# A change to a kernel

A Trainium2 kernel in Tile. Each change is traced through the code before it is run; then its result is given, and at the end why.

## The inputs

From the reference program:

~~~python
D_MODEL = 1024
BATCH = 1
SEQ = 256
DEPTH = 2
RET_HEADS = 4
RET_QK_DIM = D_MODEL // RET_HEADS
RET_V_DIM = 2 * RET_QK_DIM
RET_QK_TOTAL = RET_HEADS * RET_QK_DIM
RET_V_TOTAL = RET_HEADS * RET_V_DIM
RET_IN_COLS = 2 * RET_QK_TOTAL + 2 * RET_V_TOTAL
RET_CHUNK = 128
ROPE_BASE = 10000.0
CONV_WIDTH = 3
D_FF = 7 * D_MODEL // 2
N_EXPERTS = 8
TOP_K = 2
NORM_EPS = 1e-6
kernel_name = "hybrid_retention_shortconv_moe"
_drawn_inputs = setup_inputs
def setup_inputs(seed: int = 0) -> dict:
    key = jax.random.key(seed)
    ks = jax.random.split(key, 24)
    def w(k, shape, fan_in):
        return jax.random.normal(k, shape, jnp.float32) * (fan_in ** -0.5)
    def gain(k):
        return 1.0 + 0.02 * jax.random.normal(k, (D_MODEL,), jnp.float32)
    return {
        "x": jax.random.normal(ks[0], (BATCH, SEQ, D_MODEL), jnp.float32),
        "norm_mix0": gain(ks[1]),
        "ret_w_in": w(ks[2], (D_MODEL, RET_IN_COLS), D_MODEL),
        "ret_w_out": w(ks[3], (RET_V_TOTAL, D_MODEL), RET_V_TOTAL),
        "norm_ffn0": gain(ks[4]),
        "ffn_w_gate": w(ks[5], (D_MODEL, D_FF), D_MODEL),
        "ffn_w_up": w(ks[6], (D_MODEL, D_FF), D_MODEL),
        "ffn_w_down": w(ks[7], (D_FF, D_MODEL), D_FF),
        "norm_mix1": gain(ks[8]),
        "conv_w_in": w(ks[9], (D_MODEL, 3 * D_MODEL), D_MODEL),
        "conv_w": w(ks[10], (CONV_WIDTH, D_MODEL), CONV_WIDTH),
        "conv_w_out": w(ks[11], (D_MODEL, D_MODEL), D_MODEL),
        "norm_ffn1": gain(ks[12]),
        "moe_router": w(ks[13], (D_MODEL, N_EXPERTS), D_MODEL),
        "moe_w_gate": w(ks[14], (N_EXPERTS, D_MODEL, D_FF), D_MODEL),
        "moe_w_up": w(ks[15], (N_EXPERTS, D_MODEL, D_FF), D_MODEL),
        "moe_w_down": w(ks[16], (N_EXPERTS, D_FF, D_MODEL), D_FF),
        "norm_final": gain(ks[17]),
    }
def setup_inputs(seed=0):
    import zlib
    import numpy as np
    out = dict(_drawn_inputs(seed))
    spreads = {}
    factors = {}
    for name, (base, spread) in spreads.items():
        noise = np.random.default_rng([zlib.crc32(name.encode()), seed]).standard_normal(out[name].shape)
        drawn = base * np.exp(spread * noise) if base else spread * noise
        out[name] = __import__('jax').numpy.asarray(drawn.astype(out[name].dtype))
    for name, factor in factors.items():
        out[name] = (out[name] * factor).astype(out[name].dtype)
    return out
~~~

## The kernel

This version passes the check below. Parts that the changes do not touch are left out, as marked.

~~~python
from contextlib import ExitStack
import numpy as np
import concourse.bass as bass
import concourse.tile as tile
from concourse import mybir
F32 = mybir.dt.float32
F32R = mybir.dt.float32r
I32 = mybir.dt.int32
BF16 = mybir.dt.bfloat16
AF = mybir.ActivationFunctionType
OP = mybir.AluOpType
AX = mybir.AxisListType
P = 128
S = 256
D = 1024
NE = 8
NU = 14
EPS = 1e-6
N_DENSE = 90
N_MOE = 3 * NU * NE
NPC = N_DENSE + N_MOE
# ... lines 22 to 34 stand in the diff
        order += [N_DENSE + 3 * s, N_DENSE + 3 * s + 1]
        if s:
            order.append(N_DENSE + 3 * (s - 1) + 2)
    order.append(N_DENSE + 3 * (NU * NE - 1) + 2)
    return order
class Trunk:
    def __init__(self, ctx, tc, w, x, gT, gfin, convw, router, cst, eoh, out):
        self.ctx, self.tc, self.nc = ctx, tc, tc.nc
        self.w, self.x, self.convw, self.gfin = w, x, convw, gfin
        self.router, self.cst, self.eoh, self.out, self.gT_dram = router, cst, eoh, out, gT
        self.order = consumption_order()
        pool = lambda name, bufs, **k: ctx.enter_context(tc.tile_pool(name=name, bufs=bufs, **k))
        self.rawp = pool("raw", R_BUFS)
        self.hp = pool("wh", H_BUFS)
        self.lp = pool("wl", L_BUFS)
        self.com = pool("common", 1)
        self.sm = pool("small", 4)
# ... lines 52 to 69 stand in the diff
        elif j == NPC - 1:
            cuts = LAST_CUTS
        for f in cuts:
# ... lines 73 to 102 stand in the diff
    def split(self, h, l, src, scale=None):
        nc = self.nc
        if scale is None:
            nc.scalar.activation(h, src, AF.Copy)
            nc.vector.tensor_tensor(l, src, h.bitcast(F32), op=OP.subtract)
        else:
            nc.scalar.activation(h, src, AF.Copy, scale=scale)
            nc.vector.scalar_tensor_tensor(l, src, scale, h.bitcast(F32), op0=OP.mult, op1=OP.subtract)
    def splits(self, parts):
        nc = self.nc
        for h, l, src, scale in parts:
            nc.scalar.activation(h, src, AF.Copy, scale=scale)
        for h, l, src, scale in parts:
            nc.vector.scalar_tensor_tensor(l, src, scale, h.bitcast(F32), op0=OP.mult, op1=OP.subtract)
    def setup(self):
# ... lines 118 to 120 left out
        self.gT = self.com.tile([P, 4, 8], F32, name="gT")
        self.mhalf = self.com.tile([P, 1], F32, name="mhalf")
        nc.vector.memset(self.mhalf, -0.5)
        self.junk = self.com.tile([P, 512], BF16, name="junk")
        self.zero = self.com.tile([P, 512], BF16, name="zero")
# ... lines 126 to 139 stand in the diff
            self.nc.tensor.matmul(p, self.zero[:, 0:P], self.zero, start=True, stop=True)
    def late_setup(self):
        nc = self.nc
# ... lines 143 to 146 left out
    def new_xT(self):
        return [self.com.tile([P, 8, 256], F32R, name="xT", bufs=3) for _ in range(2)]
    def powr(self, out, src):
        self.nc.gpsimd.tensor_tensor(out, src, self.mhalf, op=OP.pow)
    def stats(self, tb):
        nc = self.nc
        ss = self.sm.tile([P, 4], F32, name="ss")
        for hf in range(2):
            nc.scalar.activation(self.junk, self.h[:, tb, hf * 512:(hf + 1) * 512], AF.Square,
                                 accum_out=ss[:, hf:hf + 1])
        return self.rstd(ss)
    def rstd(self, ss):
        nc = self.nc
        nc.vector.tensor_tensor(ss[:, 2:3], ss[:, 0:1], ss[:, 1:2], op=OP.add)
        nc.vector.tensor_scalar(ss[:, 2:3], ss[:, 2:3], 1.0 / D, EPS, op0=OP.mult, op1=OP.add)
        r = self.sm.tile([P, 1], F32, name="rs")
        self.powr(r, ss[:, 2:3])
        return r
    def to_T(self, n, xT, gi):
        nc = self.nc
        tb, q = divmod(n, 2)
        p = self.ps().rearrange("p (k t) -> p k t", k=4)
        for k in range(4):
# ... lines 170 to 196 stand in the diff
            for k in range(2):
                kb = 2 * half + k
                self.mm(o[tb], x(0, kb, tb), WH[:, k], kb == 0, False)
                self.mm(o[tb], x(1, kb, tb), WH[:, k], False, False)
# ... lines 201 to 233 stand in the diff
        for p, r in zip(o, rs):
            sg = pool.tile([P, 256], F32, name="sg", bufs=len(o))
            nc.scalar.activation(sg, p[:, 0:256], AF.Silu, scale=r)
# ... lines 237 to 240 left out
    def hid_T(self, pool, hs):
        nc = self.nc
        ntb = len(hs)
        p = self.ps()[:, 0:ntb * 256].rearrange("p (k t) -> p k t", k=2)
        for tb in range(ntb):
            for k in range(2):
                nc.tensor.transpose(p[:, k, tb * P:(tb + 1) * P], hs[tb][:, k * P:(k + 1) * P], self.ident)
        hH = pool.tile([P, 2, ntb * P], F32R, name="hH", bufs=ntb)
        hL = pool.tile([P, 2, ntb * P], F32R, name="hL", bufs=ntb)
        self.split(hH, hL, p)
        return lambda a, k, tb: (hH, hL)[a][:, k, tb * P:(tb + 1) * P]
    def retention(self, base, rp, after):
# ... lines 253 to 260 stand in the diff
        rs, rsq = [], []
        def rotary(o, name):
            a = rp.tile([P, 2, 256], F32, name="tmp", bufs=2)
            b = rp.tile([P, 2, 256], F32, name="tmp", bufs=2)
# ... lines 265 to 270 left out
        def transpose_o(og):
            oT = self.com.tile([P, 2, 4, 256], F32R, name="xT", bufs=3)
            for tb in range(2):
                p = self.ps().rearrange("p (k t) -> p k t", k=4)
                for k in range(4):
                    nc.tensor.transpose(p[:, k], og[tb][:, k * P:(k + 1) * P], self.ident)
                f = (slice(None), slice(None), slice(tb * P, (tb + 1) * P))
                self.split(oT[:, 0][f], oT[:, 1][f], p)
            return [lambda a, k, tb, q=q: oT[:, a, 2 * q + k, tb * P:(tb + 1) * P] for q in range(2)]
        x = lambda a, kb, tb: xT[a][:, kb, tb * P:(tb + 1) * P]
# ... lines 281 to 295 stand in the diff
                    nc.vector.tensor_tensor(r2, r, r, op=OP.mult)
                    nc.vector.tensor_scalar(r2, r2, 1.0 / 512, None, op0=OP.mult)
                    rsq.append(r2)
                self.late_setup()
            else:
                vp = self.gate_up(at, x, 2)
# ... lines 302 to 312 left out
            if hd:
                oT = transpose_o(prev)
            sH = rp.tile([P, 384], F32R, name="sH")
            sL = rp.tile([P, 384], F32R, name="sL")
            def scores():
                sp = self.ps()
                for d in range(2):
# ... lines 320 to 326 stand in the diff
                self.split(sH, sL, sm)
            gps = self.gate_up(at, x, 2, scores)
            at += 2
            sgs = []
            for tb in range(2):
                sg = rp.tile([P, 512], F32, name="tmp", bufs=2)
# ... lines 333 to 335 left out
            for tb in range(2):
# ... lines 337 to 343 left out
                ss = self.sm.tile([P, 4], F32, name="ss")
                nc.scalar.activation(self.junk, o, AF.Square, accum_out=ss[:, 0:1])
                nc.vector.tensor_scalar(ss[:, 1:2], ss[:, 0:1], rsq[tb], EPS, op0=OP.mult, op1=OP.add)
                self.powr(ss[:, 2:3], ss[:, 1:2])
                nc.vector.tensor_tensor(ss[:, 3:4], ss[:, 2:3], rs[tb], op=OP.mult)
                og = rp.tile([P, 512], F32, name="og", bufs=2)
# ... lines 350 to 363 stand in the diff
        for u in range(NU):
            box = {}
            def mid():
                if hs is not None:
# ... lines 368 to 416 stand in the diff
                nc.vector.tensor_scalar(ys[:, j], u[:, j, 0:256], wc[:, cb, 0:1], None, op0=OP.mult)
                for i in (1, 2):
                    nc.vector.scalar_tensor_tensor(ys[:, j], u[:, j, i:i + 256], wc[:, cb, i:i + 1], ys[:, j],
                                                   op0=OP.mult, op1=OP.add)
# ... lines 421 to 436 stand in the diff
            self.tT = self.com.tile([P, 8, 256], F32, name="xT", bufs=3)
        tb, q = divmod(n, 2)
        p = self.ps().rearrange("p (k t) -> p k t", k=4)
# ... lines 440 to 469 stand in the diff
            c2 = mp.tile([P, 8, 8], F32, name="c2")
            rank = mp.tile([P, 8], F32, name="rank")
            nc.vector.tensor_tensor(c1, lo, le, op=OP.is_gt)
            nc.vector.tensor_tensor(c2, lo, le, op=OP.is_equal)
            nc.vector.tensor_tensor(c2, c2, tri, op=OP.mult)
# ... lines 475 to 515 stand in the diff
        def gates2():
            nc.vector.tensor_tensor(ex, ex, sel, op=OP.mult)
            nc.vector.tensor_reduce(mx, ex, axis=AX.X, op=OP.add)
# ... lines 519 to 526 left out
        def overflow2():
            p = self.ps()
            self.mm(p[:, 0:1], ones, fr, True, True)
# ... lines 530 to 548 stand in the diff
            for i in range(2):
                for tb in range(2):
                    self.mm(p[:, i:i + 1], t[:, tb, i], rs[tb], tb == 0, tb == 1)
            RS[pr] = mp.tile([P, 2], F32, name="rslot", bufs=2)
            return lambda: nc.vector.tensor_copy(RS[pr], p[:, 0:2])
        def slots(pr):
            t = PS[pr].bitcast(F32)
            p = self.ps()
# ... lines 557 to 563 stand in the diff
                for tb in range(2):
                    self.mm(pg[:, i:i + 1], t[:, tb, i], gts[:, tb, e:e + 1], tb == 0, tb == 1)
            GS[pr] = mp.tile([P, 2], F32, name="gs", bufs=2)
            def ev():
                nc.scalar.activation(PT[pr].rearrange("p e b t -> p (e b t)"), p, AF.Copy)
                nc.vector.tensor_copy(GS[pr], pg[:, 0:2])
# ... lines 570 to 592 stand in the diff
            e, u = divmod(s, NU)
            pr = e // 2
            todo = []
# ... lines 596 to 603 left out
            if e and u in (1, 3):
                todo.append(lambda: scale_y(e - 1, u // 2, accs[e - 1]))
            elif e and u in (2, 4):
# ... lines 607 to 616 stand in the diff
                    todo.append(gather(pr + 1, u - 6))
            return todo
        at = base
        hs = None
        for s in range(NU * NE):
            e, u = divmod(s, NU)
            box = {}
            def mid():
                if hs is not None:
                    box["T"] = self.hid_T(mp, hs)
                box["todo"] = extras(s)
            X = XP[e]
            if s == FALLBACK_AT:
                self.fallback(mp, pos, gts, rs, tH, tL, iota)
            o = self.gate_up(at, lambda a, kb, tb: X[:, kb, a], 1, mid)
            at += 2
# ... lines 633 to 667 stand in the diff
            accs[e] = [self.bank(), self.bank()]
        self.rows(at, T, [accs[e]], ((0, 0), (0, 1)), u == 0, u == NU - 1)
    def fallback(self, mp, pos, gts, rs, tH, tL, iota):
# ... lines 671 to 673 left out
        with tc.If(n > 0), tc.For_i(0, NE, 1) as e:
# ... lines 675 to 678 left out
            for i, src in enumerate((pos, gts)):
                m = mp.tile([P, 2, 8], F32, name="colm")
                nc.vector.tensor_tensor(m, src, oh, op=OP.mult)
                nc.vector.tensor_reduce(col[:, i], m, axis=AX.X, op=OP.add)
            nc.vector.tensor_scalar(col[:, 0], col[:, 0], -128.0, None, op0=OP.add)
# ... lines 684 to 690 stand in the diff
                for i, src in enumerate((tH, tL)):
                    for tb in range(2):
# ... lines 693 to 699 stand in the diff
            nc.vector.tensor_copy(oneT.rearrange("p a t -> p (a t)"), p[:, 0:256])
            pg = self.ps()
            for tb in range(2):
# ... lines 703 to 708 left out
            wt = self.com.tile([P, 2048], F32, name="xT", bufs=3)
            def piece(k):
                nc.sync.dma_start(wt, wm[bass.ds(e, 1), k].rearrange("a p c -> p (a c)"))
                return wt
            for u in range(NU):
                o = self.ps()
                for q in range(2):
# ... lines 716 to 724 stand in the diff
                    nc.tensor.transpose(p[:, k * P:(k + 1) * P], h[:, k * P:(k + 1) * P], self.ident)
                nc.vector.tensor_copy(hT, p[:, 0:256].rearrange("p (a t) -> p a t", a=2))
                t = piece(3 * u + 2).rearrange("p (k c) -> p k c", k=2)
                for k in range(2):
                    for hf in range(2):
                        self.mm(acc[hf], hT[:, k], t[:, k, hf * 512:(hf + 1) * 512],
# ... lines 731 to 737 stand in the diff
                    self.mm(p, oneT[:, tb], ys, True, True)
                    nc.vector.tensor_tensor(self.h[:, tb, f], self.h[:, tb, f], p, op=OP.add)
    def run(self):
        tc = self.tc
        self.setup()
# ... lines 743 to 760 stand in the diff
    t.run()
def constants():
# ... lines 763 to 771 left out
    for hd in range(4):
        lgam = np.log(1.0 - 2.0 ** (-5.0 - hd))
        at = C_MASK + hd * 384
        for jb, cols, o in ((0, i, 0), (1, i[:, P:], 256)):
# ... lines 776 to 785 left out
def pack(ret_w_in, ret_w_out, ffn_w_gate, ffn_w_up, ffn_w_down, conv_w_in, conv_w_out,
         moe_w_gate, moe_w_up, moe_w_down):
    w = np.empty((NPC, P, 2048), np.float32)
    n = [0]
# ... lines 790 to 801 stand in the diff
            for q in range(2):
                r = (hd - 1) * 512 + q * 256
                put(ret_w_out[r:r + 256], 2)
    def gate_up(g, u, k):
        for q in range(2):
            t = w[n[0]].reshape(P, 4, 2, 256)
            for i, m in enumerate((g, u)):
                t[:, :, i] = m[q * 512:(q + 1) * 512, k * 256:(k + 1) * 256].reshape(4, P, 256).transpose(1, 0, 2)
            n[0] += 1
    for u in range(NU + 1):
        if u < NU:
            gate_up(ffn_w_gate, ffn_w_up, u)
        if u:
# ... lines 815 to 821 stand in the diff
    for e in range(NE):
        for u in range(NU):
# ... lines 824 to 849 left out
~~~

## The check

Each version is built for the chip and then run in the instruction-level simulator with its race detector on. The run must end, and the outputs must be finite and agree with the reference within bounds. A version can fail by a data race, a semaphore race, a deadlock, NaN or inf, wrong values, a read of memory that it has not written, or a refusal by the build. The simulator fills memory that was never written with NaN and refuses most reads of bytes that still belong to an earlier tile. Tile gives a tile its slot at its first write; tiles of one tag take their slots in the order in which the code first writes them, while other ready work may be reordered; a deadlock over slots is found when the kernel is built.

## Change 1, to the kernel above

~~~diff
--- before.py
+++ after.py
@@ -22,13 +22,16 @@
 C_ID, C_COS, C_SIN, C_MASK = 0, 128, 384, 640
 C_IOTA, C_LT, C_ONES, C_TRI, C_E = 2176, 2304, 2432, 2560, 2624
 C_ALL = 2640
-R_BUFS = 13
+R_BUFS = 14
 H_BUFS = 4
 L_BUFS = 4
 LA = 2
-WARM = 3
+WARM = 6
+WARM0 = 8
+WARM2 = 3
+FILL = 0
 LAST_CUTS = [slice(c, c + 512) for c in (0, 1024, 512, 1536)]
-FALLBACK_AT = 7 * 14 + 6
+FALLBACK_AT = 7 * 14 + 10
 def consumption_order():
     order = list(range(N_DENSE))
     for s in range(NU * NE):
@@ -52,18 +55,23 @@
         self.accp = pool("acc", 4, space=bass.MemoryType.PSUM)
         self.psp = pool("ps", 4, space=bass.MemoryType.PSUM)
         self.raw, self.W = {}, {}
+        self.extra = set()
         self.n_dma = self.n_split = 0
+        self.la, self.limit = LA, 2 * NPC - 1
     def ps(self):
         return self.psp.tile([P, 512], F32, name="ps")
     def bank(self):
         return self.accp.tile([P, 512], F32, name="acc")
     def banks(self):
         return [[self.bank(), self.bank()] for _ in range(2)]
-    def dma_next(self):
+    def dma_next(self, t=None):
         j = self.n_dma
         if j >= NPC:
             return
-        t = self.rawp.tile([P, 2048], F32, name="raw")
+        if t is None:
+            t = self.rawp.tile([P, 2048], F32, name="raw")
+        else:
+            self.extra.add(j)
         cuts = [slice(0, 2048)]
         if j < 2:
             cuts = [slice(0, 1024), slice(1024, 2048)]
@@ -73,30 +81,41 @@
             self.nc.sync.dma_start(t[:, f], self.w[self.order[j]][:, f])
         self.raw[j] = t
         self.n_dma += 1
-    def split_next(self):
+    def split_next(self, later=None):
         n = self.n_split
         j, half = divmod(n, 2)
-        new = lambda: (self.hp.tile([P, 1024], F32R, name="wh"), self.lp.tile([P, 1024], F32R, name="wl"))
+        self.W[n] = h, l = self.hp.tile([P, 1024], F32R, name="wh"), self.lp.tile([P, 1024], F32R, name="wl")
+        self.n_split += 1
         if j == NPC - 1:
-            self.W[n], self.W[n + 1] = new(), new()
-            cuts = LAST_CUTS
-            self.n_split += 2
+            for i in range(2):
+                self.split_h(n, i)
+            return
+        r = self.raw[j][:, half * 1024:(half + 1) * 1024]
+        self.nc.scalar.activation(h, r, AF.Copy)
+        def rest(eng):
+            eng.tensor_tensor(l, r, h.bitcast(F32), op=OP.subtract)
+            if half and j not in self.extra:
+                self.dma_next()
+        if later is None:
+            rest(self.nc.vector)
         else:
-            self.W[n] = new()
-            cuts = [slice(half * 1024, (half + 1) * 1024)]
-            self.n_split += 1
-        for f in cuts:
-            h, l = self.W[2 * j + f.start // 1024]
-            o = slice(f.start % 1024, f.start % 1024 + f.stop - f.start)
-            r = self.raw[j][:, f]
-            self.nc.scalar.activation(h[:, o], r, AF.Copy)
-            self.nc.vector.tensor_tensor(l[:, o], r, h[:, o].bitcast(F32), op=OP.subtract)
-        if half:
-            self.dma_next()
+            later.append(rest)
+    def quarter(self, n, i):
+        f = slice(i * 512, (i + 1) * 512)
+        h, l = self.W[n]
+        return h[:, f], l[:, f], self.raw[NPC - 1][:, n % 2 * 1024:][:, f]
+    def split_h(self, n, i):
+        h, l, r = self.quarter(n, i)
+        self.nc.scalar.activation(h, r, AF.Copy)
+    def split_l(self, n, i):
+        h, l, r = self.quarter(n, i)
+        self.nc.vector.tensor_tensor(l, r, h.bitcast(F32), op=OP.subtract)
+    def ahead(self, n):
+        while self.n_split <= min(n, self.limit):
+            self.split_next()
     def get(self, piece, half, nk):
         n = 2 * piece + half
-        while self.n_split <= min(n + LA, 2 * NPC - 1):
-            self.split_next()
+        self.ahead(n + self.la)
         return [t.rearrange("p (k c) -> p k c", k=nk) for t in self.W[n]]
     def mm(self, out, lhsT, rhs, start, stop):
         self.nc.tensor.matmul(out, lhsT, rhs, start=start, stop=stop)
@@ -126,14 +145,16 @@
         nc.vector.memset(self.zero, 0.0)
         nc.scalar.activation(self.junk[:, 0:1], self.mhalf, AF.Silu)
         nc.scalar.dma_start(self.ident, self.cst[:, C_ID:C_ID + 128])
+        nc.scalar.dma_start(self.gT, self.gT_dram)
         for tb in range(2):
             for hf in range(2):
                 f = slice(hf * 512, (hf + 1) * 512)
                 nc.sync.dma_start(self.h[:, tb, f], self.x[tb * P:(tb + 1) * P, f])
-        nc.scalar.dma_start(self.gT, self.gT_dram)
-        for _ in range(R_BUFS):
+            if tb == 0:
+                self.dma_next()
+        while self.n_dma < R_BUFS:
             self.dma_next()
-        self.warm(10)
+        self.warm(WARM0)
     def warm(self, n):
         p = self.ps()
         for _ in range(n):
@@ -170,27 +191,26 @@
             kb = 4 * q + k
             nc.tensor.transpose(p[:, k], self.h[:, tb, kb * P:(kb + 1) * P], self.ident)
         t = slice(tb * P, (tb + 1) * P)
-        self.splits([(xT[0][:, 4 * q + k, t], xT[1][:, 4 * q + k, t], p[:, k],
-                      self.gT[:, gi, 4 * q + k:4 * q + k + 1]) for k in range(4)])
+        return lambda: self.splits([(xT[0][:, 4 * q + k, t], xT[1][:, 4 * q + k, t], p[:, k],
+                                     self.gT[:, gi, 4 * q + k:4 * q + k + 1]) for k in range(4)])
     def add(self, n, accs):
         tb, hf = divmod(n, 2)
         hs = self.h[:, tb, hf * 512:(hf + 1) * 512]
         self.nc.vector.tensor_tensor(hs, hs, accs[tb][hf], op=OP.add)
-    def stationary_w(self, piece, xT):
-        W = [self.get(piece, 0, 4), self.get(piece, 1, 4)]
+    def stationary_w(self, piece, xT, early=False):
         o = self.ps().rearrange("p (j t) -> p j t", j=2)
         for j in range(2):
-            c = slice(j * P, (j + 1) * P)
-            for half, (WH, WL) in enumerate(W):
-                for k in range(4):
-                    kb = 4 * half + k
-                    self.mm(o[:, j], WH[:, k, c], xT[0][:, kb], kb == 0, False)
-                    self.mm(o[:, j], WH[:, k, c], xT[1][:, kb], False, False)
-                for k in range(4):
-                    kb = 4 * half + k
-                    self.mm(o[:, j], WL[:, k, c], xT[0][:, kb], False, kb == 7)
+            W = self.get(piece, j, 8)
+            for q in range(2):
+                ks = range(4 * q, 4 * q + 4)
+                if early:
+                    todo = [(a, b, k) for a, b in ((0, 0), (0, 1), (1, 0)) for k in ks]
+                else:
+                    todo = [(a, 0, k) for k in ks for a in range(2)] + [(0, 1, k) for k in ks]
+                for i, (a, b, k) in enumerate(todo):
+                    self.mm(o[:, j], W[b][:, k], xT[a][:, k], q == 0 and i == 0, q == 1 and i == 11)
         return o
-    def gate_up(self, piece, x, ntb, mid=None, late=None):
+    def gate_up(self, piece, x, ntb, mid=None, steps=None, first=2):
         o = [self.ps() for _ in range(ntb)]
         def part(half, tb):
             WH, WL = self.get(piece + half // 2, half % 2, 2)
@@ -201,33 +221,44 @@
             for k in range(2):
                 kb = 2 * half + k
                 self.mm(o[tb], x(0, kb, tb), WL[:, k], False, kb == 7)
-        if late is not None:
-            part(0, 0)
-            part(1, 0)
-            late()
-            part(0, 1)
-            part(1, 1)
-        for half in range(0 if late is None else 2, 4):
+        if steps is not None:
+            self.la = min(LA, H_BUFS - 2, first)
+            for i, (half, tb) in enumerate(((0, 0), (1, 0), (0, 1), (1, 1), (2, 0), (2, 1), (3, 0), (3, 1))):
+                part(half, tb)
+                if i in steps:
+                    steps[i]()
+            self.la = LA
+            return o
+        for half in range(4):
             for tb in range(ntb):
                 part(half, tb)
             if mid is not None and half == 1:
                 mid()
         return o
     ALL = ((0, 0), (0, 1), (1, 0), (1, 1))
-    def rows(self, piece, y, accs, units, first, last):
+    def rows(self, piece, y, accs, units, first, last, mid=None):
         for k in range(2):
+            if k and mid is not None:
+                mid()
             WH, WL = self.get(piece, k, 2)
             for tb, hf in units:
                 self.mm(accs[tb][hf], y(0, k, tb), WH[:, hf], first and k == 0, False)
                 self.mm(accs[tb][hf], y(1, k, tb), WH[:, hf], False, False)
             for tb, hf in units:
                 self.mm(accs[tb][hf], y(0, k, tb), WL[:, hf], False, last and k == 1)
-    def finish(self, piece, y, accs, trans):
-        for n in range(4):
+    def finish(self, piece, y, accs, trans, order=(0, 2, 1, 3), hold=1):
+        self.la = 1
+        ev = None
+        for i, n in enumerate(order):
             self.rows(piece, y, accs, (self.ALL[n],), False, True)
+            if i == 1:
+                self.ahead(2 * piece + H_BUFS - 1)
             self.add(n, accs)
-            if n:
-                trans(n - 1)
+            if ev:
+                ev()
+            ev = trans(order[i - hold]) if i >= hold else None
+        self.la = LA
+        return ev
     def swiglu(self, pool, o, rs):
         nc = self.nc
         hs = []
@@ -253,8 +284,8 @@
         nc = self.nc
         xT = self.new_xT()
         cs = rp.tile([P, 2, 256], F32, name="cs")
-        for n in range(2):
-            self.to_T(n, xT, 0)
+        ev = [self.to_T(n, xT, 0) for n in range(2)]
+        ev[0]()
         accs = self.banks()
         cos = cs[:, 0:1].to_broadcast([P, 2, 256])
         sin = cs[:, 1:2].to_broadcast([P, 2, 256])
@@ -281,15 +312,18 @@
         at = base
         prev = oT = None
         for hd in range(4):
-            mask = rp.tile([P, 384], F32, name="mask", bufs=2)
+            mask = rp.tile([P, 384], F32, name="mask")
             nc.scalar.dma_start(mask, self.cst[:, C_MASK + hd * 384:C_MASK + (hd + 1) * 384])
             if hd == 0:
-                def late():
-                    for n in (2, 3):
-                        self.to_T(n, xT, 0)
+                def step0():
+                    self.to_T(2, xT, 0)()
+                def step1():
+                    ev[1]()
+                def step3():
+                    self.to_T(3, xT, 0)()
                     nc.scalar.dma_start(cs, self.cst[:, C_COS:C_COS + 512].rearrange("p (a t) -> p a t", a=2))
-                    rs.append(self.stats(0))
-                vp = self.gate_up(at, x, 2, None, late)
+                vp = self.gate_up(at, x, 2, None, {0: step0, 1: step1, 3: step3}, 1)
+                rs.append(self.stats(0))
                 rs.append(self.stats(1))
                 for r in rs:
                     r2 = self.sm.tile([P, 1], F32, name="r2")
@@ -320,7 +354,7 @@
                     self.mm(sp[:, 0:256], kT[:, d, 0:P], qT[:, d], d == 0, d == 1)
                 for d in range(2):
                     self.mm(sp[:, 256:384], kT[:, d, P:256], qT[:, d, P:256], d == 0, d == 1)
-                sm = rp.tile([P, 384], F32, name="sm")
+                sm = rp.tile([P, 384], F32, name="tmp", bufs=2)
                 for tb, f in ((0, slice(0, 256)), (1, slice(256, 384))):
                     nc.vector.scalar_tensor_tensor(sm[:, f], sp[:, f], rs[tb], mask[:, f],
                                                    op0=OP.mult, op1=OP.mult)
@@ -350,14 +384,17 @@
                 nc.vector.scalar_tensor_tensor(og, o, ss[:, 3:4], sgs[tb], op0=OP.mult, op1=OP.mult)
                 prev.append(og)
             if hd:
+                old = oT
                 for q in range(2):
-                    self.rows(at + q, oT[q], accs, self.ALL, hd == 1 and q == 0, False)
+                    if hd == 3 and q:
+                        oT = transpose_o(prev)
+                    self.rows(at + q, old[q], accs, self.ALL, hd == 1 and q == 0, False)
                 at += 2
-        oT = transpose_o(prev)
         self.rows(at, oT[0], accs, self.ALL, False, False)
-        self.finish(at + 1, oT[1], accs, after)
-    def ffn(self, base, fp, xT, after):
+        return self.finish(at + 1, oT[1], accs, after)
+    def ffn(self, base, fp, xT, after, ev):
         x = lambda a, kb, tb: xT[a][:, kb, tb * P:(tb + 1) * P]
+        ev()
         accs = self.banks()
         at = base
         hs = rs = None
@@ -368,49 +405,56 @@
                     box["T"] = self.hid_T(fp, hs)
             if u == 0:
                 rs = []
-                def late():
-                    self.to_T(3, xT, 1)
+                def step1():
+                    self.to_T(3, xT, 1)()
                     rs.append(self.stats(0))
-                o = self.gate_up(at, x, 2, None, late)
+                o = self.gate_up(at, x, 2, None, {1: step1})
                 rs.append(self.stats(1))
             else:
                 o = self.gate_up(at, x, 2, mid)
             at += 2
             hs = self.swiglu(fp, o, rs)
             if u:
-                self.rows(at, box["T"], accs, self.ALL, u == 1, False)
+                def last():
+                    box["last"] = self.hid_T(fp, hs)
+                self.rows(at, box["T"], accs, self.ALL, u == 1, False, last if u == NU - 1 else None)
                 at += 1
-        self.finish(at, self.hid_T(fp, hs), accs, after)
-    def conv(self, base, vp, xT, after):
+        return self.finish(at, box["last"], accs, after, hold=2)
+    def conv(self, base, vp, xT, after, ev):
         nc = self.nc
         wc = vp.tile([P, 8, 3], F32, name="wc")
         nc.scalar.dma_start(wc, self.convw)
-        self.to_T(3, xT, 2)
+        late = [self.to_T(n, xT, 2) for n in (1, 3)]
+        for f in [ev] + late:
+            f()
         accs = self.banks()
-        ups = []
-        for i in range(2):
-            u = vp.tile([P, 2, 258], F32, name=f"u{i}")
-            nc.vector.memset(u[:, :, 0:2], 0.0)
-            ups.append(u)
+        u = vp.tile([P, 2, 258], F32, name="u")
+        nc.vector.memset(u[:, :, 0:2], 0.0)
+        c = u[:, :, 2:258]
         rows = vp.tile([P, 2, 256], F32, name="rows")
         r1 = rows[:, 0:1].to_broadcast([P, 2, 256])
         r2 = rows[:, 1:2].to_broadcast([P, 2, 256])
         at = base
         y = None
+        parts = lambda yT, ys: self.split(yT[0], yT[1], ys)
+        of = lambda yT: lambda a, k, tb: yT[a][:, k, tb * P:(tb + 1) * P]
         for cp in range(4):
-            pc = self.stationary_w(at, xT)
-            if cp == 0:
+            pc = self.stationary_w(at, xT, cp == 0)
+            if cp:
+                parts(y, ys)
+            else:
                 rs = [self.stats(tb) for tb in range(2)]
+                ph = self.stationary_w(at + 1, xT)
                 p = self.ps()
                 for tb in range(2):
                     nc.tensor.transpose(p[:, tb * P:(tb + 1) * P], rs[tb].to_broadcast([P, P]), self.ident)
                 nc.scalar.activation(rows[:, 0], p[:, 0:256], AF.Copy)
                 nc.scalar.activation(rows[:, 1], p[:, 0:256], AF.Square)
-            c = vp.tile([P, 2, 256], F32, name="csb", bufs=2)
             nc.vector.tensor_tensor(c, pc, r2, op=OP.mult)
-            ph = self.stationary_w(at + 1, xT)
-            u = ups[cp % 2]
-            nc.vector.tensor_tensor(u[:, :, 2:258], c, ph, op=OP.mult)
+            if cp:
+                ph = self.stationary_w(at + 1, xT)
+            nc.vector.tensor_tensor(c, c, ph, op=OP.mult)
+            self.ahead(2 * (at + 2) + 2)
             ys = vp.tile([P, 2, 256], F32, name="ysb")
             for j in range(2):
                 cb = 2 * cp + j
@@ -421,16 +465,17 @@
             nc.vector.tensor_tensor(ys, ys, r1, op=OP.mult)
             pb = self.stationary_w(at + 2, xT)
             at += 3
-            yb = vp.tile([P, 2, 256], F32, name="yb")
-            nc.vector.tensor_tensor(yb, ys, pb, op=OP.mult)
-            old = y
-            yT = [vp.tile([P, 2, 256], F32R, name=n, bufs=2) for n in ("yH", "yL")]
-            self.split(yT[0], yT[1], yb)
-            y = lambda a, k, tb, yT=yT: yT[a][:, k, tb * P:(tb + 1) * P]
+            nc.vector.tensor_tensor(ys, ys, pb, op=OP.mult)
+            if cp == 3:
+                last = self.com.tile([P, 2, 2, 256], F32R, name="xT", bufs=3)
+                last = [last[:, a] for a in range(2)]
+                parts(last, ys)
             if cp:
-                self.rows(at, old, accs, self.ALL, cp == 1, False)
+                self.rows(at, of(y), accs, self.ALL, cp == 1, False)
                 at += 1
-        self.finish(at, y, accs, after)
+            y = [vp.tile([P, 2, 256], F32R, name=n) for n in ("yH", "yL")] if cp < 3 else last
+        y = of(y)
+        return self.finish(at, y, accs, after, (0, 1, 2, 3))
     def plain_T(self, n):
         nc = self.nc
         if n == 0:
@@ -440,30 +485,30 @@
         for k in range(4):
             kb = 4 * q + k
             nc.tensor.transpose(p[:, k], self.h[:, tb, kb * P:(kb + 1) * P], self.ident)
-        dst = self.tT[:, 4 * q:4 * q + 4, tb * P:(tb + 1) * P]
-        if q:
-            nc.vector.tensor_copy(dst, p)
-        else:
-            nc.scalar.activation(dst, p, AF.Copy)
-        if n == 1:
-            self.rs0 = self.stats(0)
-    def moe(self, base, mp):
+        h, tH, tL = (t[:, tb, q * 512:q * 512 + 512] for t in (self.h, self.tH, self.tL))
+        def ev():
+            nc.scalar.activation(self.tT[:, 4 * q:4 * q + 4, tb * P:(tb + 1) * P], p, AF.Copy)
+            nc.scalar.activation(tH, h, AF.Copy)
+            nc.gpsimd.tensor_tensor(tL, h, tH.bitcast(F32), op=OP.subtract)
+            if n == 1:
+                self.rs0 = self.stats(0)
+        return ev
+    def moe(self, base, ev, mp):
         nc, tc = self.nc, self.tc
         cm, gR, tT = self.cm, self.gR, self.tT
         iota, LT, ones = (cm[:, c - C_IOTA:c - C_IOTA + 128] for c in (C_IOTA, C_LT, C_ONES))
         tri = cm[:, C_TRI - C_IOTA:C_TRI - C_IOTA + 64].rearrange("p (a b) -> p a b", a=8)
         ebase = cm[:, C_E - C_IOTA:C_E - C_IOTA + 16].rearrange("p (a b) -> p a b", a=2)
-        tH = mp.tile([P, 2, D], F32R, name="tH")
-        tL = mp.tile([P, 2, D], F32R, name="tL")
+        tH, tL = self.tH, self.tL
         small = lambda name, shape: mp.tile([P] + shape, F32, name=name)
         lg, sel, off, pos, gts = (small(n, [2, 8]) for n in ("lg", "sel", "off", "pos", "gts"))
         rs = []
-        pl = [self.ps(), None]
+        pl = [self.bank() for _ in range(2)]
         def logits(tb, q):
             for kb in range(4 * q, 4 * q + 4):
                 self.mm(pl[tb][:, 0:8], tT[:, kb, tb * P:(tb + 1) * P], gR[:, kb], kb == 0, kb == 7)
         def select(tb):
-            nc.vector.tensor_scalar(lg[:, tb], pl[tb][:, 0:8], rs[tb], None, op0=OP.mult)
+            nc.vector.tensor_copy(lg[:, tb], pl[tb][:, 0:8])
             le = lg[:, tb, :, None].to_broadcast([P, 8, 8])
             lo = lg[:, tb, None, :].to_broadcast([P, 8, 8])
             c1 = mp.tile([P, 8, 8], F32, name="c1")
@@ -475,41 +520,21 @@
             nc.vector.tensor_tensor(c1, c1, c2, op=OP.add)
             nc.vector.tensor_reduce(rank, c1, axis=AX.X, op=OP.add)
             nc.vector.tensor_scalar(sel[:, tb], rank, 2.0, None, op0=OP.is_lt)
-        pp = [self.ps(), None]
-        def position(tb):
-            nc.vector.tensor_scalar(off[:, tb], sel[:, tb], -1000.0, 1000.0, op0=OP.mult, op1=OP.add)
-            nc.vector.tensor_tensor(pos[:, tb], off[:, tb], pp[tb][:, 0:8], op=OP.add)
-        def one_hot(pr, t, tb):
-            for i in range(2):
-                e = 2 * pr + i
-                nc.vector.tensor_scalar(t[:, tb, i], iota, pos[:, tb, e:e + 1], None, op0=OP.is_equal)
+        pp = self.bank()
+        def positions():
+            self.mm(pp[:, 8:16], LT, sel[:, 1], False, True)
+            nc.vector.tensor_scalar(off, sel, -1000.0, 1000.0, op0=OP.mult, op1=OP.add)
+            nc.vector.tensor_tensor(pos, off, pp[:, 0:16].rearrange("p (a b) -> p a b", a=2), op=OP.add)
+        def one_hot(pr, t):
+            nc.vector.tensor_tensor(t, iota[:, None, None, :].to_broadcast([P, 2, 2, P]),
+                                    pos[:, :, 2 * pr:2 * pr + 2, None].to_broadcast([P, 2, 2, P]), op=OP.is_equal)
         new_oneh = lambda: mp.tile([P, 2, 2, P], F32R, name="oneh")
         PS = {0: new_oneh()}
-        rs.append(self.rs0)
-        rs.append(self.stats(1))
-        logits(0, 0)
-        logits(0, 1)
-        self.plain_T(3)
-        for tb in range(2):
-            nc.scalar.activation(tH[:, tb], self.h[:, tb], AF.Copy)
-            nc.gpsimd.tensor_tensor(tL[:, tb], self.h[:, tb], tH[:, tb].bitcast(F32), op=OP.subtract)
-        pl[1] = self.ps()
-        logits(1, 0)
-        logits(1, 1)
-        select(0)
-        self.mm(pp[0][:, 0:8], LT, sel[:, 0], True, True)
-        pp[1] = self.ps()
-        self.mm(pp[1][:, 0:8], ones, sel[:, 0], True, False)
-        self.warm(WARM)
-        select(1)
-        self.mm(pp[1][:, 0:8], LT, sel[:, 1], False, True)
-        position(0)
-        one_hot(0, PS[0], 0)
-        position(1)
-        one_hot(0, PS[0], 1)
         mx = small("mx", [2])
         ex = small("ex", [2, 8])
         def gates1():
+            for tb in range(2):
+                nc.vector.tensor_scalar(lg[:, tb], lg[:, tb], rs[tb], None, op0=OP.mult)
             nc.vector.tensor_reduce(mx, lg, axis=AX.X, op=OP.max)
             nc.vector.tensor_tensor(ex, lg, mx[:, :, None].to_broadcast([P, 2, 8]), op=OP.subtract)
             nc.gpsimd.tensor_tensor(ex, ebase, ex, op=OP.pow)
@@ -530,19 +555,25 @@
             self.ovf = mp.tile([P, 1], I32, name="ovf")
             return lambda: nc.vector.tensor_copy(self.ovf, p[:, 0:1])
         PT, XP, GS, RS = {}, {}, {}, {}
-        def gather(pr, kb):
+        def gather_tb(pr, kb, p, tb):
+            for src in (tH, tL):
+                self.mm(p[:, 0:256], src[:, tb, kb * P:(kb + 1) * P], PS[pr][:, tb],
+                        tb == 0 and src is tH, tb == 1 and src is tL)
+        def new_X(e):
+            XP[e] = self.com.tile([P, 8, 2, P], F32R, name="xT", bufs=3)
+        def gathered(pr, kb, p, which):
             if kb == 0:
-                for e in (2 * pr, 2 * pr + 1):
-                    XP[e] = self.com.tile([P, 8, 2, P], F32R, name="xT", bufs=3)
-            t = PS[pr]
+                for i in which:
+                    if 2 * pr + i not in XP:
+                        new_X(2 * pr + i)
+            X = {i: XP[2 * pr + i] for i in which}
+            return lambda: self.splits([(X[i][:, kb, 0], X[i][:, kb, 1], p[:, i * P:(i + 1) * P],
+                                         self.gT[:, 3, kb:kb + 1]) for i in which])
+        def gather(pr, kb, which=(0, 1)):
             p = self.ps()
             for tb in range(2):
-                for src in (tH, tL):
-                    self.mm(p[:, 0:256], src[:, tb, kb * P:(kb + 1) * P], t[:, tb],
-                            tb == 0 and src is tH, tb == 1 and src is tL)
-            X = [XP[2 * pr + i] for i in range(2)]
-            return lambda: self.splits([(X[i][:, kb, 0], X[i][:, kb, 1], p[:, i * P:(i + 1) * P],
-                                         self.gT[:, 3, kb:kb + 1]) for i in range(2)])
+                gather_tb(pr, kb, p, tb)
+            return gathered(pr, kb, p, which)
         def rslot(pr):
             t = PS[pr].bitcast(F32)
             p = self.ps()
@@ -557,7 +588,7 @@
             for i in range(2):
                 for tb in range(2):
                     nc.tensor.transpose(p[:, (2 * i + tb) * P:(2 * i + tb + 1) * P], t[:, tb, i], self.ident)
-            PT[pr] = mp.tile([P, 2, 2, P], F32R, name="onehT", bufs=2)
+            PT[pr] = mp.tile([P, 2, 2, P], F32R, name="onehT")
             pg = self.ps()
             for i in range(2):
                 e = 2 * pr + i
@@ -570,23 +601,50 @@
             return ev
         YS = {}
         def scale_y(e, hf, accs):
-            YS[hf] = [mp.tile([P, 512], F32R, name=n) for n in ("ysH", "ysL")]
+            if hf == 0:
+                t = self.com.tile([P, 2, 2, 512], F32R, name="xT", bufs=3)
+                for i in range(2):
+                    YS[i] = [t[:, i, a] for a in range(2)]
             self.split(YS[hf][0], YS[hf][1], accs[hf], GS[e // 2][:, e % 2:e % 2 + 1])
         def scatter(e, hf):
             f = slice(hf * 512, (hf + 1) * 512)
-            ps = []
-            for tb in range(2):
-                st = PT[e // 2][:, e % 2, tb]
-                p = self.ps()
-                self.mm(p, st, YS[hf][0], True, False)
-                self.mm(p, st, YS[hf][1], False, True)
-                ps.append(p)
+            ps = [self.ps() for _ in range(2)]
+            for a in range(2):
+                for tb in range(2):
+                    self.mm(ps[tb], PT[e // 2][:, e % 2, tb], YS[hf][a], a == 0, a == 1)
             def ev():
                 for tb in range(2):
                     nc.vector.tensor_tensor(self.h[:, tb, f], self.h[:, tb, f], ps[tb], op=OP.add)
             return ev
-        for kb in range(8):
-            gather(0, kb)()
+        rs.append(self.rs0)
+        logits(0, 0)
+        logits(0, 1)
+        last = self.plain_T(3)
+        ev()
+        last()
+        logits(1, 0)
+        select(0)
+        logits(1, 1)
+        new_X(0)
+        for _ in range(2):
+            self.dma_next(self.com.tile([P, 2048], F32, name="xT", bufs=3))
+        select(1)
+        self.mm(pp[:, 0:8], LT, sel[:, 0], True, True)
+        self.mm(pp[:, 8:16], ones, sel[:, 0], True, False)
+        self.warm(WARM)
+        later = []
+        self.split_next(later)
+        later.pop()(nc.gpsimd)
+        self.split_next(later)
+        positions()
+        self.warm(WARM2)
+        one_hot(0, PS[0])
+        rs.append(self.stats(1))
+        later.pop()(nc.vector)
+        for kb in range(3):
+            gather(0, kb, (0,))()
+        for kb in range(3, 8):
+            gather(0, kb, (0,))()
         rslot(0)()
         accs = {}
         def extras(s):
@@ -607,10 +665,12 @@
                 todo.append(scatter(e - 1, u // 2 - 1))
             elif e % 2 == 0 and u == 5:
                 todo.append(slots(pr))
+            elif e == 0 and u > 9:
+                todo += [gather(0, 2 * (u - 10) + i, (1,)) for i in range(2)]
             elif e % 2 and pr < 3:
                 if u == 5:
                     PS[pr + 1] = t = new_oneh()
-                    todo += [lambda: one_hot(pr + 1, t, 0), lambda: one_hot(pr + 1, t, 1)]
+                    todo.append(lambda: one_hot(pr + 1, t))
                 elif u > 5:
                     if u == 6:
                         todo.append(rslot(pr + 1))
@@ -633,35 +693,53 @@
             for t in box["todo"]:
                 t()
             hs = self.swiglu(mp, o, [RS[e // 2][:, e % 2:e % 2 + 1]])
+            if s == NU * NE - 1:
+                self.limit = 2 * NPC - 3
             if s:
                 self.moe_down(at, box["T"], s - 1, accs)
                 at += 1
         gfin = self.com.tile([P, D], F32, name="xT", bufs=3)
         nc.gpsimd.dma_start(gfin, bass.AP(tensor=self.gfin.tensor, offset=self.gfin.offset, ap=[[0, P], [1, D]]))
+        n = 2 * NPC - 2
+        self.limit = n + 1
+        self.split_next()
+        self.split_next()
+        self.split_l(n, 0)
+        self.split_l(n + 1, 0)
         T = self.hid_T(mp, hs)
+        self.split_l(n, 1)
+        self.split_l(n + 1, 1)
         last = NE - 1
-        ss = [self.sm.tile([P, 4], F32, name="ss") for _ in range(2)]
-        ev = None
-        for hf in range(2):
-            self.rows(at, T, [accs[last]], ((0, hf),), False, True)
-            scale_y(last, hf, accs[last])
-            if ev:
-                ev()
-                self.squares(ss, 0)
-            ev = scatter(last, hf)
-        ev()
-        self.squares(ss, 1)
+        ss = self.sm.tile([P, 2, 2], F32, name="ss2")
+        y = self.com.tile([P, 2, D], F32, name="xT", bufs=3)
+        cols = [slice(hf * 512, (hf + 1) * 512) for hf in range(2)]
+        def squares(hf):
+            for tb in range(2):
+                nc.scalar.activation(self.junk, self.h[:, tb, cols[hf]], AF.Square, accum_out=ss[:, tb, hf:hf + 1])
+        ev = []
+        self.rows(at, T, [accs[last]], ((0, 0),), False, True)
+        scale_y(last, 0, accs[last])
+        self.rows(at, T, [accs[last]], ((0, 1),), False, True, lambda: ev.append(scatter(last, 0)))
+        ev[0]()
+        scale_y(last, 1, accs[last])
+        squares(0)
         for tb in range(2):
-            r = self.rstd(ss[tb])
-            y = self.com.tile([P, D], F32, name="xT", bufs=3)
+            nc.gpsimd.tensor_tensor(y[:, tb, cols[0]], self.h[:, tb, cols[0]], gfin[:, cols[0]], op=OP.mult)
+        scatter(last, 1)()
+        squares(1)
+        r = self.sm.tile([P, 2], F32, name="rfin")
+        nc.vector.tensor_tensor(r, ss[:, :, 0], ss[:, :, 1], op=OP.add)
+        nc.vector.tensor_scalar(r, r, 1.0 / D, EPS, op0=OP.mult, op1=OP.add)
+        nc.gpsimd.tensor_tensor(r, r, self.mhalf.to_broadcast([P, 2]), op=OP.pow)
+        for tb in range(2):
             for hf in range(2):
-                f = slice(hf * 512, (hf + 1) * 512)
-                nc.vector.scalar_tensor_tensor(y[:, f], self.h[:, tb, f], r, gfin[:, f], op0=OP.mult, op1=OP.mult)
-                nc.sync.dma_start(self.out[tb * P:(tb + 1) * P, f], y[:, f])
-    def squares(self, ss, hf):
-        for tb in range(2):
-            self.nc.scalar.activation(self.junk, self.h[:, tb, hf * 512:(hf + 1) * 512], AF.Square,
-                                      accum_out=ss[tb][:, hf:hf + 1])
+                f = y[:, tb, cols[hf]]
+                if hf:
+                    nc.vector.scalar_tensor_tensor(f, self.h[:, tb, cols[hf]], r[:, tb:tb + 1], gfin[:, cols[hf]],
+                                                   op0=OP.mult, op1=OP.mult)
+                else:
+                    nc.scalar.activation(f, f, AF.Copy, scale=r[:, tb:tb + 1])
+                nc.sync.dma_start(self.out[tb * P:(tb + 1) * P, cols[hf]], f)
     def moe_down(self, at, T, s, accs):
         e, u = divmod(s, NU)
         if u == 0:
@@ -684,7 +762,7 @@
             one = mp.tile([P, 2, P], F32, name="oneh")
             for tb in range(2):
                 nc.vector.tensor_scalar(one[:, tb], iota, col[:, 0, tb:tb + 1], None, op0=OP.is_equal)
-            xT = self.com.tile([P, 10, P], F32, name="xT", bufs=3)
+            xT = self.com.tile([P, 16, P], F32, name="xT", bufs=3)
             hT = xT[:, 8:10]
             for kb in range(8):
                 p = self.ps()
@@ -693,7 +771,7 @@
                         self.mm(p[:, 0:P], src[:, tb, kb * P:(kb + 1) * P].bitcast(F32), one[:, tb],
                                 i == 0 and tb == 0, i == 1 and tb == 1)
                 nc.vector.tensor_scalar(xT[:, kb], p[:, 0:P], self.gT[:, 3, kb:kb + 1], None, op0=OP.mult)
-            oneT = mp.tile([P, 2, P], F32, name="onehT", bufs=2)
+            oneT = xT[:, 14:16]
             p = self.ps()
             for tb in range(2):
                 nc.tensor.transpose(p[:, tb * P:(tb + 1) * P], one[:, tb], self.ident)
@@ -716,9 +794,9 @@
                     t = piece(3 * u + q).rearrange("p (k c) -> p k c", k=4)
                     for k in range(4):
                         self.mm(o, xT[:, 4 * q + k], t[:, k], q == 0 and k == 0, q == 1 and k == 3)
-                sg = mp.tile([P, 256], F32, name="ysH")
+                sg = xT[:, 10:12].rearrange("p a t -> p (a t)")
                 nc.scalar.activation(sg, o[:, 0:256], AF.Silu, scale=gs[:, 1:2])
-                h = mp.tile([P, 256], F32, name="ysL")
+                h = xT[:, 12:14].rearrange("p a t -> p (a t)")
                 nc.vector.scalar_tensor_tensor(h, o[:, 256:512], gs[:, 1:2], sg, op0=OP.mult, op1=OP.mult)
                 p = self.ps()
                 for k in range(2):
@@ -731,7 +809,7 @@
                                 u == 0 and k == 0, u == NU - 1 and k == 1)
             for hf in range(2):
                 f = slice(hf * 512, (hf + 1) * 512)
-                ys = mp.tile([P, 512], F32, name="ysH")
+                ys = xT[:, 10:14].rearrange("p a t -> p (a t)")
                 nc.vector.tensor_scalar(ys, acc[hf], gs[:, 0:1], None, op0=OP.mult)
                 for tb in range(2):
                     p = self.ps()
@@ -743,18 +821,20 @@
         xT = {}
         def after(gi):
             def f(n):
-                if n == 0:
+                if gi not in xT:
                     xT[gi] = self.new_xT()
-                self.to_T(n, xT[gi], gi)
+                return self.to_T(n, xT[gi], gi)
             return f
         pool = lambda name: tc.tile_pool(name=name, bufs=1, reuse_waits="tile")
         with pool("ret") as rp:
-            self.retention(0, rp, after(1))
+            ev = self.retention(0, rp, after(1))
         with pool("ffn") as fp:
-            self.ffn(32, fp, xT[1], after(2))
+            ev = self.ffn(32, fp, xT[1], after(2), ev)
+        tp = self.ctx.enter_context(pool("rows"))
+        self.tH, self.tL = (tp.tile([P, 2, D], F32R, name=n) for n in ("tH", "tL"))
         with pool("conv") as vp:
-            self.conv(74, vp, xT[2], self.plain_T)
-        self.moe(90, self.ctx.enter_context(pool("moe")))
+            ev = self.conv(74, vp, xT[2], self.plain_T, ev)
+        self.moe(90, ev, self.ctx.enter_context(pool("moe")))
 def body(ctx, tc, *args):
     t = Trunk(ctx, tc, *args)
     ctx.enter_context(tc.manual_schedule())
@@ -790,12 +870,15 @@
     def put(m, nkb):
         w[n[0]].reshape(P, nkb, 2048 // nkb)[:] = m.reshape(nkb, P, 2048 // nkb).transpose(1, 0, 2)
         n[0] += 1
+    def put2(m):
+        w[n[0]].reshape(P, 2, 8, P)[:] = m.reshape(8, P, 2, P).transpose(1, 2, 0, 3)
+        n[0] += 1
     for hd in range(5):
         if hd < 4:
             for q in range(2):
                 put(ret_w_in[q * 512:(q + 1) * 512, 2048 + hd * 512:2048 + (hd + 1) * 512], 4)
-            put(ret_w_in[:, hd * 256:(hd + 1) * 256], 8)
-            put(ret_w_in[:, 1024 + hd * 256:1024 + (hd + 1) * 256], 8)
+            put2(ret_w_in[:, hd * 256:(hd + 1) * 256])
+            put2(ret_w_in[:, 1024 + hd * 256:1024 + (hd + 1) * 256])
             for q in range(2):
                 put(ret_w_in[q * 512:(q + 1) * 512, 4096 + hd * 512:4096 + (hd + 1) * 512], 4)
         if hd:
@@ -815,7 +898,7 @@
             put(ffn_w_down[(u - 1) * 256:u * 256], 2)
     for cp in range(4):
         for o in (1024, 2048, 0):
-            put(conv_w_in[:, o + cp * 256:o + (cp + 1) * 256], 8)
+            put2(conv_w_in[:, o + cp * 256:o + (cp + 1) * 256])
         if 0 < cp:
             put(conv_w_out[(cp - 1) * 256:cp * 256], 2)
     put(conv_w_out[768:1024], 2)
~~~

### Trace

1. The hunks in order.
- Constants: `R_BUFS` 14, warm counts, `FALLBACK_AT` 108.
- `dma_next(t)` may fill a caller's tile; `split_next` is rewritten (deferred low part, last piece in quarters); `ahead`, `la` and `limit` are new.
- Setup reorders its DMAs.
- `to_T` and `plain_T` return their evacuation.
- `stationary_w` takes its halves by output column, with `put2` in `pack`.
- `gate_up` gains `steps`, `rows` gains `mid`, `finish` gains `order` and `hold`.
- Retention: `mask` has one buffer, `sm` moves to tag `tmp`, and one `transpose_o` moves.
- Conv: one `u`, in-place `c` and `ys`, single `yH`/`yL`, and `last` in tag `xT`.
- MoE: `tH`/`tL` move to pool `rows`; `pl` and `pp` move to `acc`; `one_hot` is one instruction; expert 1 is gathered late; `YS` moves to `xT`; `onehT` has one buffer; the tail is new.
- Fallback scratch moves into `xT`.

2. Space in bytes. raw 14*8192 = 114688, wh and wl 32768, xT 24576, h 8192, junk and zero 2048, cm 1856, ident 512, and about 1 KiB of gR, gT and small tiles give near 185700. The limit is about 208 KiB. Conv adds tH/tL 16384, u about 2080, rows 2048, ysb 2048, yH/yL 4096 and wc 96, which is 26752, so about 212450. That fits by about 400. MoE adds 16384, oneh and onehT 4096, hH/hL 2048, sg and hidden 2048, and under 2 KiB of small tiles, which is less. The printed retention tiles are cs 2048, tmp 4096, mask 1536, sH/sL 3072 and og 4096 = 14848. That leaves about 12.4 KiB for the q, k and v tiles, whose lines are left out, so this sum cannot be closed. It is a residual risk.

3. Does the first `gate_up` read xT before it is written? Parts (0,0) read tb 0, kb 0-1, from `ev[0]()`. `step0` writes n=2. Part (1,0) reads kb 2-3 of n=0. `step1` runs `ev[1]` (n=1). Parts (0,1) and (1,1) read n=2, and `step3` writes n=3 before (2,1). All are covered. PSUM `ps` holds at most T1, o0, T2 and one more, which is 4 slots.

4. The `finish` orders. Retention, order 0,2,1,3, hold 1: trans(0) comes after add(2), trans(2) after add(1), trans(1) after add(3). The last is returned and run first in `ffn`, and `step1` does n=3 before (2,1). FFN, hold 2: trans(0) at i=2, trans(2) at i=3 and returned; conv adds 1 and 3. Conv, order 0..3: n=0, 1 and then 2 is returned; `stats(0)` runs in ev of n=1 after add(0) and add(1). `moe` calls `plain_T(3)`, then `ev()`, then `last()`. Every quarter is made once, after its add.

5. Weight slots, 4 each. In `finish`, `self.ahead(2 * piece + H_BUFS - 1)` leaves 2p..2p+3 live, exactly four, and 2p-1 was last used earlier. In `steps` with la 2, (1,0) splits to b+3 while b is still needed by (0,1): four. Index b+4 comes at (2,0), after both uses of b. In conv, `self.ahead(2 * (at + 2) + 2)` leaves three live. No cycle.

6. `stationary_w`: `put2` gives [P, half, kb, 128 columns]; `get(piece, j, 8)` gives `W[b][:, k]` as 128 columns of block k. The products are HH, HL and LH in both orders. Start is at the first of 24 and stop at the last. Start for j=1 clears the bank's written bits, but j=0 is complete, and the Trainium skill's PSUM page says that bits, not data, are cleared.

7. Retention `oT`: at hd 3, q=1, a new oT is written while `old[1]` is still to be read. xT[0] was last read by the hd 3 gate, so its two slots are free. `new_xT` then needs two slots: the old oT's and one of those. It closes. `sm` in `tmp` is read by its split before the `sg` tiles come.

8. Conv data flow: `parts(y, ys)` at cp reads cp-1's `ys` before the new `ysb` is written. `rows` at the end of cp uses that y with weights (cp-1), as `pack` puts them. `yH` is next written at cp+1, after those rows. At cp 3 `last` takes the third xT slot. `u[:, :, 0:2]` is never overwritten, since `c` starts at column 2. In FFN, `box["last"]` is the second of two hH buffers.

9. MoE entry. Splits stand at 181 (piece 90), so n_dma = 14+91 = 105; the extras are j=105 and 106. Do three xT slots suffice? tT holds one; the other two, from conv's `last` and xT[2], have been read out. The extras take these, and XP[0] is first written in a gather, after the logits' reads of tT. Piece 105 is index 15 of the MoE stream, consumed near s=5. XP[1] is first written at s=10. `if half and j not in self.extra` keeps the raw count at 14. Splits 182 and 183 make four live with 180 and 181. The GpSimd subtract has SBUF operands only.

10. Later xT life: e=1 has XP1 and YS (u 1-4), then XP2 and XP3 from u=6: three. Fallback at e=7, u=10 has XP7, its xT and wt: three. The tail has gfin, YS and y: three. `onehT`: slots(1) at e=2, u=5 follows scatter(1) at u=2 and 4. PS[0] is still whole at s=10-13; the new oneh comes at e=1, u=5.

11. `pp`: columns 0:8 are closed before the ones matmul starts on 8:16; LT on sel[1] then adds with start False to bits that ones set. Warm matmuls use another bank. acc order is pl0, pl1, pp, then accs[0] on the fourth and on pl0, read by `select`. Two gathers per mid hold o plus two `ps`, with hid_T's fourth slot evacuated.

12. `select` now ranks unscaled logits; one positive factor per row does not alter the ranks, and `gates1` multiplies by rs afterwards. `one_hot` has at most three free dimensions ([8,2],[1,2],[0,128]) for pos, and the tile order tb, i matches the old one. The Trainium skill lists three 3-D patterns for this instruction.

13. Tail. `limit` 2*NPC-3 stops the last piece from being split early; gate_up's furthest look-ahead is 2*NPC-5+2, the same value. The two `split_next` calls make h quarters, and four `split_l` calls cover (n,0),(n+1,0),(n,1),(n+1,1) before `rows`. `scatter(last, 0)` in `mid` reads YS[0], written by `scale_y(last, 0)`. The open group of bank hf=1 is elsewhere. y column 0 is h*gfin, then times r; column 1 is done in one step; both after the squares of their halves.

14. Fallback ranges: xT blocks 0-7, hT 8-9, sg 10-11, h 12-13, ys 10-13 (after the loop over u), oneT 14-15. Disjoint where live.

15. Weighing: no fault is found. The riskiest new access is the extra weight DMA into `xT`, closed by its consumption near s=5, before XP[1] at s=10. The main doubt is the retention pool's space, whose tile lines are left out. The forecast is a pass.

Verdict before the run: it passes the check (chance of passing: 84 in 100).

### Result

The version passed the check.

## Why change 1 passed

A near version deadlocked:

~~~text
DeadlockException: Deadlock detected!
Tile raw_13397 (needed by I-13398, InstDMACopy from kernel.py::78) is waiting for a slot of tag 'raw' (without tag= or offset=, a tile's tag is its name) of pool 'raw' (bufs=14); all of that tag's slots are held by raw_13010, raw_13033, raw_13062, raw_13093, raw_13116, raw_13151, raw_13179, raw_13202, raw_13231, raw_13259, raw_13282, raw_13317, raw_13345, raw_13368.
If the tiles on a line above must be live at the same time, raise bufs= for their tag or give some of them another tag.
  line 915, in kernel: with tile.TileContext(nc) as tc, ExitStack() as ctx:
~~~

From that version to this one (the hunks that bear on the fault; 11 others are left out):

~~~diff
--- before.py
+++ after.py
@@ -56,4 +56,5 @@
         self.psp = pool("ps", 4, space=bass.MemoryType.PSUM)
         self.raw, self.W = {}, {}
+        self.extra = set()
         self.n_dma = self.n_split = 0
         self.la, self.limit = LA, 2 * NPC - 1
@@ -70,4 +71,6 @@
         if t is None:
             t = self.rawp.tile([P, 2048], F32, name="raw")
+        else:
+            self.extra.add(j)
         cuts = [slice(0, 2048)]
         if j < 2:
@@ -92,5 +95,5 @@
         def rest(eng):
             eng.tensor_tensor(l, r, h.bitcast(F32), op=OP.subtract)
-            if half:
+            if half and j not in self.extra:
                 self.dma_next()
         if later is None:
~~~

The place most easily broken is the raw-weight ring. Conv's `finish` at piece 89 splits through index 181, so pieces 0 to 90 are split and 14 + 91 = 105 pieces are loaded: raw holds 91 to 104, exactly 14. `self.dma_next(self.com.tile(...))` then loads pieces 105 and 106 into tag `xT`. Splitting 91 to 104 frees 14 raw slots and fetches 107 to 120. Piece 105 frees an `xT` slot but no raw slot. `if half and j not in self.extra` therefore skips the fetch there, and 106 likewise.

The near version had only `if half:`. At piece 105 it asked for piece 121 while 107 to 120 held every slot. The first of those is split only later in the code, so from there on the raw loads ran ahead of the freed raw slots. The message fits: `raw_13397`, "needed by" an `InstDMACopy`, waits while "all of that tag's slots are held by" 14 tiles. It does not name the piece. Eleven other hunks differ between the two versions and are not printed; the message names only the `raw` slots, and the printed lines alone give this count. The rule, from the code and the message, is that each new raw load needs a freed raw slot, and a piece in `xT` frees none. The kernel before the change put every piece in `raw`, so each finished piece freed one.

On a chip. No chip run of this version is shown, and a pass in the simulator leaves that open.

The trace in hindsight. Step 9 decided it: its 105 loaded pieces, extras 105 and 106, and `if half and j not in self.extra` recount correctly, though it did not follow what happens without that test. Step 2 has one slip of units, since the room it leaves for the q, k and v tiles is about 12.4 thousand bytes, which is near 12.2 KiB. Step 15 named the extra load as the riskiest access but closed it by its `xT` lifetime, piece 105 at s=5 against XP[1] at s=10, rather than by the raw count. Step 2 left retention's space open because its q, k and v tiles are left out; the build's pass settles that they fit. It also settles the slot orders of steps 5, 7 and 10 for the build.

To carry over. When a change loads some items of a ring-fed stream into another pool's tiles, check that finishing such an item does not also request a new ring slot, since it frees none.
